# A change to a kernel

A Trainium2 kernel in raw Bass. Each change is traced through the code before it is run; then its result is given, and at the end why.

## The inputs

From the reference program:

~~~python
D_MODEL = 1024
BATCH = 1
SEQ = 512
DEPTH = 1
GRID_W = 64
CTX_LEN = 256
N_HEADS = 8
QK_NOPE_DIM = 64
QK_ROPE_DIM = 32
V_HEAD_DIM = 64
Q_LORA_RANK = 384
KV_LORA_RANK = 256
ROPE_THETA = 10000.0
CONV_DIM = 512
CONV_WIDTH = 3
D_FF = 2816
Q_BLOCK = 128
EPS = 1e-6
ATTN_DIM = N_HEADS * V_HEAD_DIM
KV_END = KV_LORA_RANK
KR_END = KV_END + QK_ROPE_DIM
Q_END = KR_END + Q_LORA_RANK
CX_END = Q_END + CONV_DIM
CB_END = CX_END + CONV_DIM
CC_END = CB_END + CONV_DIM
GA_END = CC_END + D_MODEL
GC_END = GA_END + D_MODEL
IN_COLS = GC_END
kernel_name = 'hybrid_mla_shortconv_convffn_dit_block'
_drawn_inputs = setup_inputs
def setup_inputs(seed: int = 0) -> dict:
    key = jax.random.key(seed)
    ks = jax.random.split(key, 24)
    L, D = DEPTH, D_MODEL
    def nrm(k, shape, fan_in, gain=1.0):
        return jax.random.normal(k, shape, jnp.float32) * (gain * fan_in ** -0.5)
    def norm_gain(k, shape):
        return 1.0 + 0.05 * jax.random.normal(k, shape, jnp.float32)
    def bias(k, shape):
        return 0.02 * jax.random.normal(k, shape, jnp.float32)
    return {
        'x': jax.random.normal(ks[0], (BATCH, SEQ, D), jnp.float32),
        'c': jax.random.normal(ks[1], (BATCH, D), jnp.float32),
        'ctx': jax.random.normal(ks[2], (BATCH, CTX_LEN, D), jnp.float32),
        'c_ctx': jax.random.normal(ks[3], (D,), jnp.float32),
        'w_ada': nrm(ks[4], (L, D, 6 * D), D, 0.5),
        'b_ada': bias(ks[5], (L, 6 * D)),
        'norm1_g': norm_gain(ks[6], (L, D)),
        'w_in': nrm(ks[7], (L, D, IN_COLS), D),
        'q_norm_g': norm_gain(ks[8], (L, Q_LORA_RANK)),
        'kv_norm_g': norm_gain(ks[9], (L, KV_LORA_RANK)),
        'w_uq': nrm(ks[10], (L, Q_LORA_RANK, N_HEADS * (QK_NOPE_DIM + QK_ROPE_DIM)), Q_LORA_RANK),
        'w_ukv': nrm(ks[11], (L, KV_LORA_RANK, N_HEADS * (QK_NOPE_DIM + V_HEAD_DIM)), KV_LORA_RANK),
        'conv_w': nrm(ks[12], (L, CONV_WIDTH, CONV_DIM), CONV_WIDTH),
        'conv_b': bias(ks[13], (L, CONV_DIM)),
        'w_attn_out': nrm(ks[14], (L, ATTN_DIM, D), ATTN_DIM),
        'w_conv_out': nrm(ks[15], (L, CONV_DIM, D), CONV_DIM),
        'w_o': nrm(ks[16], (L, D, D), D),
        'norm2_g': norm_gain(ks[17], (L, D)),
        'w_up': nrm(ks[18], (L, D, 2 * D_FF), D),
        'ffn_conv_w': nrm(ks[19], (L, CONV_WIDTH, 2 * D_FF), CONV_WIDTH),
        'ffn_conv_b': bias(ks[20], (L, 2 * D_FF)),
        'w_down': nrm(ks[21], (L, D_FF, D), D_FF),
        'final_g': norm_gain(ks[22], (D,)),
    }
def setup_inputs(seed=0):
    import zlib
    import numpy as np
    out = dict(_drawn_inputs(seed))
    spreads = {}
    factors = {'ctx': 8.0,
     'c_ctx': 4.159,
     'norm1_g': 3.045,
     'q_norm_g': 8.0,
     'kv_norm_g': 8.0,
     'w_uq': 4.16,
     'conv_b': 26.147,
     'norm2_g': 3.579,
     'ffn_conv_b': 8.0}
    for name, (base, spread) in spreads.items():
        noise = np.random.default_rng([zlib.crc32(name.encode()), seed]).standard_normal(out[name].shape)
        drawn = base * np.exp(spread * noise) if base else spread * noise
        out[name] = __import__('jax').numpy.asarray(drawn.astype(out[name].dtype))
    for name, factor in factors.items():
        out[name] = (out[name] * factor).astype(out[name].dtype)
    return out
~~~

## The kernel

This version passes the check below. Parts that the changes do not touch are left out, as marked.

~~~python
from contextlib import ExitStack
import numpy as np
import concourse.bass as bass
from concourse import mybir
F32 = mybir.dt.float32
F32R = mybir.dt.float32r
ACT = mybir.ActivationFunctionType
ALU = mybir.AluOpType
AX = mybir.AxisListType
P = 128
D = 1024
T = 512
C = 256
K = T + C
GRID_W = 64
HEADS = 8
NOPE, ROPE, VDIM = 64, 32, 64
QK = NOPE + ROPE
QR, KVR = 384, 256
CONV = 512
FF = 2816
# ... lines 22 to 30 left out
DT = D // P
QT, KVT, CT, FT = QR // P, KVR // P, CONV // P, FF // P
TT, CTT, KT = T // P, C // P, K // P
SCALE = float(QK) ** -0.5
SLOTS = 4
UNIT = 1024
BANK = 512
R_C, R_CC, R_BADA, R_N1, R_N2, R_FG = 0, 8, 16, 64, 72, 80
R_QG = 88
R_KVG = R_QG + QT
R_CB = R_KVG + KVT
R_CW = R_CB + CT
R_END0 = R_CW + 3 * CT
R_FW = P
R_FB = R_FW + 6 * FT
R_END = R_FB + 2 * FT
U_ADA = 0
U_Q = U_ADA + 2 * DT
U_KV = U_Q + QT
U_KR = U_KV + KVT
U_UQ = U_KR + 1
U_V = U_UQ + HEADS // 2
U_N = U_V + 1
U_CONV = U_N + 1
# ... lines 55 to 60 left out
def build(nc, x, c, ctx, c_ctx, w_ada, b_ada, norm1_g, w_in, q_norm_g, kv_norm_g, w_uq, w_ukv, conv_w,
# ... lines 62 to 64 left out
    with stack:
        def sem(name):
            return stack.enter_context(nc.semaphore(name))
        def sb(name, shape, dt=F32, scope=stack):
            return scope.enter_context(nc.sbuf_tensor(name, shape, dt))
# ... lines 70 to 74 left out
        work = sb("work", [P, 6, T])
        tab = sb("tab", [P, T])
        ident = sb("ident", [P, P])
        ones = sb("ones", [P, P])
        eps = sb("eps", [P, 1])
        prm = sb("prm", [P, R_END])
# ... lines 81 to 83 left out
        cvec = sb("cvec", [P, DT, 2])
        small = sb("small", [P, 32])
        early = ExitStack()
        xt = sb("xt", [P, KT, D], scope=early)
# ... lines 88 to 90 left out
        chi = sb("chi", [P, DT, C], F32R, scope=early)
        clo = sb("clo", [P, DT, C], F32R, scope=early)
        xnT = sb("xnT", [P, DT, K], scope=early)
        ht = sb("ht", [P, 2, K], scope=early)
        early.close()
        att = ExitStack()
        qhi = sb("qhi", [P, HEADS, T], F32R, scope=att)
        qlo = sb("qlo", [P, HEADS, T], F32R, scope=att)
# ... lines 99 to 105 stand in the diff
        ptlo = sb("ptlo", [P, KT, T], F32R, scope=att)
        ckhi = sb("ckhi", [P, KVT, K], F32R, scope=att)
        cklo = sb("cklo", [P, KVT, K], F32R, scope=att)
        khi = sb("khi", [P, 2, K], F32R, scope=att)
        klo = sb("klo", [P, 2, K], F32R, scope=att)
        vs = sb("vs", [P, KT, HEADS, 2 * VDIM], F32R, scope=att)
        pr = ExitStack()
        ckraw = sb("ckraw", [P, KVT, K], scope=pr)
# ... lines 114 to 142 left out
        ps = stack.enter_context(nc.psum_tensor("ps", [P, 8, BANK], F32))
        def wide(bank):
            return ps[:, bank:bank + 2, :].rearrange("p b n -> p (b n)")[:, 0:K]
        raw_loaded = [sem(f"raw_loaded{s}") for s in range(SLOTS)]
        w_hi, w_lo, w_used = sem("w_hi"), sem("w_lo"), sem("w_used")
        S = {}
        def s(name):
            if name not in S:
                S[name] = sem(name)
            return S[name]
        def wait(e, semaphore, value):
            if not (isinstance(value, int) and value <= 0):
                e.wait_ge(semaphore, value)
# ... lines 156 to 170 left out
        def column_tile(slot, w, c0, kt=DT):
# ... lines 172 to 183 left out
        def plain(t, slot, n=UNIT):
# ... lines 185 to 199 left out
        def split_hi(act, u, slot):
            arrived(act, u, slot)
            wait(act, w_used, u - SLOTS + 1)
            rv, hv, _ = views(u, slot)
            for n, (r, h) in enumerate(zip(rv, hv)):
                ins = nc.scalar.activation(h, r, ACT.Copy)
            ins.then_inc(w_hi, 1)
        def split_lo(e, u, slot, engine=None):
            e.wait_ge(w_hi, u + 1)
            rv, hv, lv = views(u, slot)
            for r, h, l in zip(rv, hv, lv):
                ins = (engine or nc.gpsimd).tensor_tensor(out=l, in0=r, in1=h.bitcast(F32), op=ALU.subtract)
            ins.then_inc(w_lo, 1)
# ... lines 213 to 219 left out
        def keys_ready(e, pair, part):
            if (pair, part) == (HEADS // 2 - 1, 1):
                used(e, U_N)
            else:
                e.wait_ge(s("k_ps"), 2 * pair + part + 1)
        flat = work[:].rearrange("p a n -> p (a n)")
        sqk = [flat[:, m * K:(m + 1) * K] for m in range(2)]
        def qval(h):
            return (work[:, 3, :], qtmp[:])[h % 2]
        def probs(g):
            if g % 3 < 2:
                return prob[:, g % 3, :]
            return flat[:, 2 * T:2 * T + K]
        kraw = flat[:, 2 * T + K:2 * T + 2 * K]
        def neg_max(g):
            return small[:, 14 + g % 4:15 + g % 4]
# ... lines 236 to 243 stand in the diff
            pe.matmul(o, l[0], r[0], start=start, stop=False)
            pe.matmul(o, l[0], r[1], start=False, stop=False)
            return pe.matmul(o, l[1], r[0], start=False, stop=stop)
        def project(pe, o, slot, hi, lo, kt=DT, k0=0, start=True, stop=True):
            for k in range(kt):
                last = mm3(pe, o, (tile_of(whi, slot, k0 + k), tile_of(wlo, slot, k0 + k)),
                           (hi[:, k, :], lo[:, k, :]), start and k == 0, stop and k == kt - 1)
            return last
        def x3_add(dve, d):
            dve.wait_ge(s("x3_sq"), d + 1)
            if d == 0:
                nc.vector.tensor_copy(work[:, 2, :], work[:, 0, :]).then_inc(s("x3_ssq"), 1)
            else:
                dve.wait_ge(s("x3_ssq"), d)
                nc.vector.tensor_tensor(out=work[:, 2, :], in0=work[:, 2, :], in1=work[:, d % 2, :], op=ALU.add).then_inc(s("x3_ssq"), 1)
# ... lines 259 to 268 stand in the diff
            for m in range(KVT):
                u = U_KV + m
                load(sp, u, u % SLOTS, column_tile(u % SLOTS, w_in, m * P))
            kr = raw[:, U_KR % SLOTS, 0:DT * QK].rearrange("p (k n) -> p k n", n=QK)
            load(sp, U_KR, U_KR % SLOTS, [(kr[:, k:k + 4, :], rows_of(w_in, k, k + 4, KR_END - QK, QK)) for k in (0, 4)])
            for m in range(4):
                slot = (U_UQ + m) % SLOTS
                view = raw[:, slot, 0:2 * QT * QK].rearrange("p (k h n) -> p k h n", k=QT, n=QK)
                load(sp, U_UQ + m, slot, [(view[:, :, h, :], rows_of(w_uq, 0, QT, (2 * m + h) * QK, QK)) for h in (0, 1)])
# ... lines 278 to 284 left out
            def load_ada2(n, k, g):
# ... lines 286 to 288 left out
                rows = w_ada[k * P:(k + 1) * P, :] if isinstance(k, int) else w_ada[bass.ds(k * P, P), :]
# ... lines 290 to 327 left out
            for n in range(2):
                sp.wait_ge(s("y_act"), TT * (n + 1))
                sp.wait_ge(s("y_dve"), 3 * (n + 1))
                sp.dma_start(out_v[:, :, n * 512:(n + 1) * 512], yo[:, :, n * 512:(n + 1) * 512]).then_inc(s("stored"), 16)
            sp.wait_ge(s("stored"), 32)
        @block.gpsimd
        def _(pool):
            nc.gpsimd.memset(ident[:], 0.0).then_inc(s("consts"), 1)
            nc.gpsimd.memset(ones[:], 1.0).then_inc(s("consts"), 1)
            nc.gpsimd.memset(eps[:], EPS).then_inc(s("consts"), 1)
            pool.wait_ge(s("consts"), 3)
# ... lines 339 to 356 stand in the diff
                src = kraw[h % 2 * NOPE:(h % 2 + 1) * NOPE, :]
                nc.gpsimd.tensor_scalar(khi[0:NOPE, h % 2, :], src, 1.0, None, ALU.mult).then_inc(s("k_hi"), 1)
                if h % 2 == 0:
                    pool.wait_ge(s("k_hi"), h + 1)
                    nc.gpsimd.tensor_tensor(out=klo[0:NOPE, 0, :], in0=src, in1=khi[0:NOPE, 0, :].bitcast(F32),
                                            op=ALU.subtract).then_inc(s("k_lo_even"), 1)
            def diagonals(h):
                pool.wait_ge(s("rsum"), h + 1)
                wait(pool, s("r_ps"), h)
                nc.gpsimd.tensor_tensor(out=diag.rearrange("p (t n) -> p t n", n=P), in0=ident[:].unsqueeze(1).to_broadcast([P, TT, P]),
                                        in1=inv_sum.unsqueeze(2).to_broadcast([P, TT, P]), op=ALU.mult).then_inc(s("diag"), 1)
# ... lines 368 to 392 left out
            pool.wait_ge(s("o_lo"), HEADS)
            for u in range(U_CONV + 4, U_MERGE):
                split_lo(pool, u, u % SLOTS)
            with pool.Fori(0, (U_DOWN - U_MERGE) // 4) as i:
                for n in range(4):
                    split_lo(pool, U_MERGE + 4 * i + n, n)
            with pool.Fori(0, FT // 4) as i:
                for n in range(4):
                    split_lo(pool, U_DOWN + 4 * i + n, n)
            for k in range(FT // 4 * 4, FT):
# ... lines 403 to 436 stand in the diff
                                     .rearrange("p (k n) -> p k n", n=P), ACT.Copy).then_inc(s("xT_act"), 1)
            for u in range(U_ADA, U_Q):
                split_hi(act, u, u % SLOTS)
                if u % 2 == 1 and u // 2 < KT:
                    t = u // 2
                    act.wait_ge(s(f"x_loaded{t}"), 16)
                    wait(act, s("x_ssq"), t)
                    nc.scalar.activation(ht[:].rearrange("p a n -> p (a n)")[:, 0:D], xt[:, t, :], ACT.Square,
                                         accum_out=small[:, t:t + 1]).then_inc(s("x_ssq"), 1)
                    act.wait_ge(s("x_ssq"), t + 1)
                    nc.scalar.activation(small[:, 8 + t:9 + t], small[:, t:t + 1], ACT.Sqrt, bias=eps[:, 0:1],
                                         scale=1.0 / D).then_inc(s("x_rms"), 1)
# ... lines 449 to 451 left out
            split_hi(act, U_Q + 1, (U_Q + 1) % SLOTS)
            used(act, U_Q - 1)
            nc.scalar.activation(rows1[:, 0:D], ps[0:4, 0:2, :].rearrange("p b n -> p (b n)"), ACT.Copy).then_inc(s("rows1_act"), 1)
            split_hi(act, U_Q + 2, (U_Q + 2) % SLOTS)
            act.wait_ge(s("mods1"), 8)
            for n in range(2 * DT):
                k, (lo, hi, to, g, m) = n % DT, ((0, T, hhi, 0, mod), (T, K, chi, 1, modc))[n // DT]
                nc.scalar.activation(to[:, k, :], xnT[:, k, lo:hi], ACT.Identity, bias=m[:, k:k + 1],
# ... lines 460 to 497 stand in the diff
                else:
# ... lines 499 to 516 stand in the diff
                act.wait_ge(s("pv_ps"), 2 * h + 2)
                wait(act, s("o_sum"), h)
                nc.scalar.activation(work[r, 0, :], ps[VDIM:P, 7, :], ACT.Copy).then_inc(s("o_part"), 1)
            def output_hi(h):
                r = slice((h % 2) * VDIM, (h % 2 + 1) * VDIM)
                act.wait_ge(s("o_val"), h + 1)
                nc.scalar.activation(qhi[r, h // 2 * 2, :], work[r, 1, :], ACT.Copy).then_inc(s("o_hi"), 1)
# ... lines 524 to 547 left out
            for j in range(CT):
# ... lines 549 to 556 left out
                nc.scalar.activation(y, work[:, 3 * (j % 2) + 1, :], ACT.Identity, bias=prm[:, R_CB + j:R_CB + j + 1],
                                     scale=prm[:, R_CW + CT + j:R_CW + CT + j + 1]).then_inc(s("c_mid"), 1)
# ... lines 559 to 596 left out
            for k in range(DT):
                act.wait_ge(s("h2_t"), k + 1)
                nc.scalar.activation(hhi[:, k, :], work[:, k % 2, :], ACT.Identity,
                                     bias=mod[:, 3 * DT + k:3 * DT + k + 1]).then_inc(s("h2_hi"), 1)
            def up(i, first):
                for jj in range(2):
                    j = 2 * i + jj
                    for n in range(2):
# ... lines 605 to 609 left out
                        nc.scalar.activation(work[:, 3 * jj + n, :], ps[:, 2 * jj + n, :], ACT.Identity,
                                             bias=col(prm, R_FB + n * FT + j),
                                             scale=col(prm, R_FW + 2 * FT + n * FT + j)).then_inc(s("up_mid"), 1)
# ... lines 613 to 626 left out
            for d in range(DT):
                act.wait_ge(s("x3_sum"), d + 1)
                wait(act, s("x3_ssq"), d - 1)
                nc.scalar.activation(work[:, d % 2, :], x2T[:, d, :], ACT.Square).then_inc(s("x3_sq"), 1)
                nc.scalar.activation(yT[:, d, :], x2T[:, d, :], ACT.Copy, scale=prm[:, R_FG + d:R_FG + d + 1]).then_inc(s("y_t"), 1)
            act.wait_ge(s("x3stat_ps"), 1)
            nc.scalar.activation(small[:, 0:TT], ps[:, 7, 0:TT], ACT.Sqrt, bias=eps[:, 0:1], scale=1.0 / D).then_inc(s("x3_rms"), 1)
            for d in (3, 7):
                act.wait_ge(s("x3_rinv"), 1)
                act.wait_ge(s("y_ps"), d + 1)
                for t in range(TT):
                    nc.scalar.activation(yo[:, t, d * P:(d + 1) * P], ps[:, d, t * P:(t + 1) * P], ACT.Copy,
# ... lines 639 to 646 stand in the diff
                dve.wait_ge(s("xT_ps"), t + 1)
                nc.vector.tensor_copy(xnT[:, 0:4, t * P:(t + 1) * P], ps[:, 4 + 2 * (t % 2), :]
                                      .rearrange("p (k n) -> p k n", n=P)).then_inc(s("xT_dve"), 1)
            for u in range(U_ADA, U_Q):
                split_lo(dve, u, u % SLOTS, nc.vector)
                if u % 2 == 1 and u // 2 < KT:
                    t = u // 2
                    dve.wait_ge(s("x_rms"), t + 1)
                    nc.vector.reciprocal(small[:, 24 + t:25 + t], small[:, 8 + t:9 + t]).then_inc(s("x_rinv"), 1)
                    dve.wait_ge(s("x_rinv"), t + 1)
# ... lines 657 to 665 stand in the diff
            dve.wait_ge(s("mods1"), 2)
            for n, m in enumerate((mod[:, 0:2 * DT], modc[:])):
                nc.vector.tensor_tensor(out=m, in0=cols[:, 2 + n, :], in1=m, op=ALU.add).then_inc(s("mods1"), 1)
            dve.wait_ge(s("mods1"), 4)
            for g, m in ((0, mod), (1, modc)):
                nc.vector.scalar_tensor_tensor(out=gain[:, g, :], in0=m[:, DT:2 * DT], scalar=1.0, in1=prm[:, R_N1:R_N1 + DT],
                                               op0=ALU.add, op1=ALU.mult).then_inc(s("mods1"), 2)
            for n in range(2 * DT):
                k, (lo, hi, dst, src) = n % DT, ((0, T, hlo, hhi), (T, K, clo, chi))[n // DT]
                dve.wait_ge(s("h_t"), n + 1)
                dve.wait_ge(s("h_hi"), n + 1)
                nc.vector.tensor_tensor(out=dst[:, k, :], in0=ht[:, n % 2, lo:hi], in1=src[:, k, :].bitcast(F32),
# ... lines 678 to 751 stand in the diff
                nc.vector.reciprocal(inv_sum, exp_sum(TT * h, TT)).then_inc(s("rsum"), 1)
            def output_value(h):
                r = slice((h % 2) * VDIM, (h % 2 + 1) * VDIM)
                dve.wait_ge(s("o_part"), h + 1)
                wait(dve, s("o_lo"), h)
                nc.vector.tensor_tensor(out=work[r, 1, :], in0=ps[0:VDIM, 7, :], in1=work[r, 0, :], op=ALU.add).then_inc(s("o_sum"), 1)
# ... lines 758 to 769 stand in the diff
                if g + 2 < HEADS * TT:
                    maxima(g + 2)
                if t == 2:
                    inverse(h)
                dve.wait_ge(s("pt_hi"), 2 * g + 1)
                nc.vector.tensor_tensor(out=ptlo[:, 0:4, t * P:(t + 1) * P], in0=ps[:, 4, :].rearrange("p (k n) -> p k n", n=P),
                                        in1=pthi[:, 0:4, t * P:(t + 1) * P].bitcast(F32), op=ALU.subtract).then_inc(s("pt_lo0"), 1)
# ... lines 777 to 905 left out
            nc.vector.reciprocal(small[:, 4:4 + TT], small[:, 0:TT]).then_inc(s("x3_rinv"), 1)
            dve.wait_ge(s("x3_rinv"), 1)
            inv = small[:, 4:4 + TT].unsqueeze(2).to_broadcast([P, TT, P])
            for d in (0, 1, 2, 4, 5, 6):
                dve.wait_ge(s("y_ps"), d + 1)
                nc.vector.tensor_tensor(out=yo[:, :, d * P:(d + 1) * P], in0=ps[:, d, :].rearrange("p (t n) -> p t n", n=P),
                                        in1=inv, op=ALU.mult).then_inc(s("y_dve"), 1)
# ... lines 913 to 920 stand in the diff
            for u in range(U_ADA, U_Q):
                k, half = (u - U_ADA) // 2, (u - U_ADA) % 2
                unit(u)
                for b in range(2):
                    for w in (whi, wlo):
                        last = pe.matmul(ps[:, 2 * half + b, :], chl[:, k, :], tile_of(w, u % SLOTS, b, 512),
                                         start=k == 0 and w is whi, stop=k == DT - 1 and w is wlo)
                last.then_inc(w_used, 1)
                t = u // 2
                if u % 2 == 1 and t < KT:
                    pe.wait_ge(s("x_norm"), t + 1)
                    wait(pe, s("xT_dve"), t - 1)
                    wait(pe, s("xT_act"), t - 1)
                    for m in range(DT):
# ... lines 935 to 961 stand in the diff
                if n == 0:
                    pe.wait_ge(s("h_lo"), 2 * DT)
# ... lines 964 to 980 stand in the diff
                wait(pe, s("q_nope"), h - 3)
                slot = (U_UQ + h // 2) % SLOTS
                for k in range(QT):
                    w = tuple(t[:, slot, (2 * k + h % 2) * P:(2 * k + h % 2 + 1) * P] for t in (whi, wlo))
                    last = mm3(pe, ps[:, 4 + h % 4, :], w, (cqhi[:, k, :], cqlo[:, k, :]), k == 0, k == QT - 1)
                last.then_inc(s("q_ps") if h % 2 == 0 else w_used, 1)
            def keys(pair, part):
                lo, hi = ((0, T), (T, K))[part]
                slot = U_N % SLOTS
                wait(pe, s("k_raw"), 2 * pair + part)
                wait(pe, s("o_val"), 2 * pair - 2)
                for k in range(KVT):
# ... lines 993 to 1019 stand in the diff
                    last = mm3(pe, ps[:, 2 * (g % 2) + bank, 0:hi - lo], q,
                               (khi[0:QK, h % 2, lo:hi], klo[0:QK, h % 2, lo:hi]), True, True)
                last.then_inc(s("s_ps"), 1)
            def transposes(g):
                pe.wait_ge(s("p_exp"), g + 1)
                for half, lo, hi in ((0, 0, 4), (1, 4, KT)):
                    wait(pe, s("pt_lo" if half else "pt_lo0"), g)
                    for kt in range(lo, hi):
                        last = pe.transpose(ps[:, 4 + half, (kt - lo) * P:(kt - lo + 1) * P], probs(g)[:, kt * P:(kt + 1) * P], ident[:])
                    last.then_inc(s("t_ps" if half else "t_ps0"), 1)
            def output(h, half):
# ... lines 1031 to 1033 left out
                for kt in range(KT):
                    for n, p_ in enumerate((pthi, ptlo)):
                        last = pe.matmul(ps[:, 7, q], vs[:, kt, h, :], p_[:, kt, q], start=kt == 0 and n == 0,
# ... lines 1037 to 1184 left out
    table = np.zeros((2, 2, 2, axis // 2, T), np.float32)
    for a, at in enumerate((t // GRID_W, t % GRID_W)):
        ang = (inv[:, None] * at[None, :].astype(np.float32)).astype(np.float32)
        table[0, a] = np.cos(ang)
        table[1, a, 0] = -np.sin(ang)
        table[1, a, 1] = np.sin(ang)
# ... lines 1191 to 1208 left out
~~~

## The check

Each version is built for the chip and then run in the instruction-level simulator with its race detector on. The run must end, and the outputs must be finite and agree with the reference within bounds. A version can fail by a data race, a semaphore race, a deadlock, NaN or inf, wrong values, a read of memory that it has not written, or a refusal by the build. The simulator fills memory that was never written with NaN and refuses most reads of bytes that still belong to an earlier tile.

## Change 1, to the kernel above

~~~diff
--- before.py
+++ after.py
@@ -99,7 +99,8 @@
         cq = ExitStack()
         cqhi = sb("cqhi", [P, QT, T], F32R, scope=cq)
         cqlo = sb("cqlo", [P, QT, T], F32R, scope=cq)
-        cqraw = sb("cqraw", [P, QT, T], scope=cq)
+        krot = sb("krot", [P, K], scope=cq)
+        krot2 = sb("krot2", [P, T], scope=cq)
         qtmp = sb("qtmp", [P, T], scope=cq)
         cq.close()
         pthi = sb("pthi", [P, KT, T], F32R, scope=att)
@@ -236,8 +237,12 @@
         def exp_sum(g, n=1):
             return small[:, 18 + g % 8:18 + g % 8 + n]
         inv_sum = small[:, 8:8 + TT]
+        q_rms = small[:, 4:4 + TT]
+        q_scale = small[:, 26:26 + TT]
+        def neg_bias(g):
+            return small[:, g % 4:g % 4 + 1]
         diag = work[:, 5, :]
-        G = flat[:, 0:3 * P].rearrange("p (g n) -> p g n", n=P)
+        G = flat[:, 0:4 * P].rearrange("p (g n) -> p g n", n=P)
         def tile_of(t, slot, k, n=P):
             return t[:, slot, k * n:(k + 1) * n]
         def mm3(pe, o, l, r, start, stop):
@@ -259,10 +264,32 @@
         block = stack.enter_context(nc.Block())
         @block.sync
         def _(sp):
+            def rows_to(g, r0, a, n):
+                sp.dma_start(G[r0:r0 + n, g, :], a).then_inc(s("prm_loaded" if g == 0 else "prm_ffn_loaded"), 16)
+            fw = ffn_conv_w.rearrange("k (r n) -> (k r) n", n=P)
+            small_loads = [
+                (0, R_BADA - 16, b_ada.rearrange("(r n) -> r n", n=P), 48),
+                (0, R_N1 - 16, norm1_g.rearrange("(r n) -> r n", n=P), DT),
+                (0, R_N2 - 16, norm2_g.rearrange("(r n) -> r n", n=P), DT),
+                (0, R_FG - 16, final_g.rearrange("(r n) -> r n", n=P), DT),
+                (0, R_QG - 16, q_norm_g.rearrange("(r n) -> r n", n=P), QT),
+                (0, R_KVG - 16, kv_norm_g.rearrange("(r n) -> r n", n=P), KVT),
+                (0, R_CB - 16, conv_b.rearrange("(r n) -> r n", n=P), CT),
+                (0, R_CW - 16, conv_w.rearrange("k (r n) -> (k r) n", n=P), 3 * CT),
+                (1, 0, fw[0:P, :], P),
+                (2, 0, fw[P:6 * FT, :], 6 * FT - P),
+                (2, 6 * FT - P, ffn_conv_b.rearrange("(r n) -> r n", n=P), 2 * FT)]
             for u in range(U_ADA, U_Q):
                 k, at = (u - U_ADA) // 2, (u - U_ADA) % 2 * D
                 load(sp, u, u % SLOTS, [(raw[:, u % SLOTS, n:n + 512], w_ada[k * P:(k + 1) * P, at + n:at + n + 512])
                                         for n in (0, 512)])
+                if u % 2 == 1 and u // 2 < KT:
+                    t = u // 2
+                    rows = x[t * P:(t + 1) * P, :] if t < TT else ctx[(t - TT) * P:(t - TT + 1) * P, :]
+                    sp.dma_start(xt[:, t, :], rows).then_inc(s(f"x_loaded{t}"), 16)
+                if u >= 5:
+                    rows_to(*small_loads[u - 5])
+            sp.dma_start(tab[64:P, :], rope_tab).then_inc(s("tab_loaded"), 16)
             for m in range(QT):
                 u = U_Q + m
                 load(sp, u, u % SLOTS, column_tile(u % SLOTS, w_in, KR_END + m * P))
@@ -339,18 +366,25 @@
             nc.gpsimd.affine_select(out=ident[:], in_=ident[:], compare_op=ALU.not_equal, fill=1.0, base=0,
                                     pattern=[[-1, P]], channel_multiplier=1).then_inc(s("consts"), 1)
             nc.gpsimd.memset(chl[:].bitcast(F32), 0.0).then_inc(s("chl_zero"), 1)
+            pool.wait_ge(w_lo, U_Q + 1)
+            split_lo(pool, U_Q + 1, (U_Q + 1) % SLOTS)
             pool.wait_ge(s("mods1"), 8)
             for n in range(2 * DT):
                 k, (lo, hi, g, m) = n % DT, ((0, T, 0, mod), (T, K, 1, modc))[n // DT]
                 wait(pool, s("h_lo"), n - 1)
                 nc.gpsimd.tensor_scalar(ht[:, n % 2, lo:hi], xnT[:, k, lo:hi], gain[:, g, k:k + 1],
                                         m[:, k:k + 1], ALU.mult, ALU.add).then_inc(s("h_t"), 1)
-                if n == 4:
-                    pool.wait_ge(w_lo, U_Q)
-                if n in (4, 8, 11, 14):
-                    split_lo(pool, U_Q + (4, 8, 11, 14).index(n), (U_Q + (4, 8, 11, 14).index(n)) % SLOTS)
-            for u in range(U_Q + 4, U_CONV):
+                if n in (7, 11):
+                    split_lo(pool, U_Q + 2 + (7, 11).index(n), (U_Q + 2 + (7, 11).index(n)) % SLOTS)
+            for u in range(U_Q + 4, U_V):
                 split_lo(pool, u, u % SLOTS)
+            for h in range(HEADS):
+                pool.wait_ge(s("q_hi"), h + 1)
+                nc.gpsimd.tensor_tensor(out=qlo[0:QK, h, :], in0=qval(h)[0:QK, :], in1=qhi[0:QK, h, :].bitcast(F32),
+                                        op=ALU.subtract).then_inc(s("q_lo"), 1)
+                if h in (1, 3):
+                    split_lo(pool, U_V + h // 2, (U_V + h // 2) % SLOTS)
+            pool.wait_ge(s("q_lo"), HEADS)
             def keys_split(h):
                 pool.wait_ge(s("k_raw"), h // 2 * 2 + 2)
                 wait(pool, s("s_ps"), TT * (h - 1))
@@ -403,34 +437,16 @@
                 split_lo(pool, U_DOWN + k, k % 4)
         @block.scalar
         def _(act):
-            def rows_to(g, r0, a, n):
-                act.dma_start(G[r0:r0 + n, g, :], a).then_inc(s("prm_loaded" if g == 0 else "prm_ffn_loaded"), 16)
-            rows_to(0, R_C, c.rearrange("a (r n) -> (a r) n", n=P), 8)
-            rows_to(0, R_CC, c_ctx.rearrange("(r n) -> r n", n=P), 8)
-            rows_to(0, R_BADA, b_ada.rearrange("(r n) -> r n", n=P), 48)
-            rows_to(0, R_N1, norm1_g.rearrange("(r n) -> r n", n=P), DT)
-            rows_to(0, R_N2, norm2_g.rearrange("(r n) -> r n", n=P), DT)
-            rows_to(0, R_FG, final_g.rearrange("(r n) -> r n", n=P), DT)
-            rows_to(0, R_QG, q_norm_g.rearrange("(r n) -> r n", n=P), QT)
-            rows_to(0, R_KVG, kv_norm_g.rearrange("(r n) -> r n", n=P), KVT)
-            rows_to(0, R_CB, conv_b.rearrange("(r n) -> r n", n=P), CT)
-            rows_to(0, R_CW, conv_w.rearrange("k (r n) -> (k r) n", n=P), 3 * CT)
-            for t in range(TT):
-                act.dma_start(xt[:, t, :], x[t * P:(t + 1) * P, :]).then_inc(s(f"x_loaded{t}"), 16)
-            for t in range(CTT):
-                act.dma_start(xt[:, TT + t, :], ctx[t * P:(t + 1) * P, :]).then_inc(s(f"x_loaded{TT + t}"), 16)
-            fw = ffn_conv_w.rearrange("k (r n) -> (k r) n", n=P)
-            rows_to(1, 0, fw[0:P, :], P)
-            rows_to(2, 0, fw[P:6 * FT, :], 6 * FT - P)
-            rows_to(2, 6 * FT - P, ffn_conv_b.rearrange("(r n) -> r n", n=P), 2 * FT)
-            act.dma_start(tab[64:P, :], rope_tab).then_inc(s("tab_loaded"), 16)
-            act.wait_ge(s("prm"), 1)
-            nc.scalar.activation(cvec[:].rearrange("p k s -> p s k"), prm[:, 0:2 * DT].rearrange("p (s k) -> p s k", k=DT),
+            for n, v in enumerate((c.rearrange("a (r n) -> (a r) n", n=P), c_ctx.rearrange("(r n) -> r n", n=P))):
+                act.dma_start(G[n * DT:(n + 1) * DT, 3, :], v).then_inc(s("c_loaded"), 16)
+            act.wait_ge(s("consts"), 4)
+            nc.scalar.activation(small[:, 30:31], eps[:, 0:1], ACT.Silu).then_inc(s("table"), 1)
+            act.wait_ge(s("c_ps"), 1)
+            nc.scalar.activation(cvec[:].rearrange("p k s -> p s k"), ps[:, 7, 0:2 * DT].rearrange("p (s k) -> p s k", k=DT),
                                  ACT.Silu).then_inc(s("cvec"), 1)
             act.wait_ge(s("cvec"), 1)
             act.wait_ge(s("chl_zero"), 1)
             nc.scalar.activation(chl[:, :, 0:2], cvec[:], ACT.Copy).then_inc(s("chl_hi"), 1)
-            act.wait_ge(s("consts"), 4)
             def xT_copy(t):
                 act.wait_ge(s("xT_ps"), t + 1)
                 nc.scalar.activation(xnT[:, 4:8, t * P:(t + 1) * P], ps[:, 5 + 2 * (t % 2), :]
@@ -460,38 +476,43 @@
                                      scale=gain[:, g, k:k + 1]).then_inc(s("h_hi"), 1)
                 if n == DT - 1:
                     split_hi(act, U_KV, U_KV % SLOTS)
+            def keys_raw(pair, part):
+                lo, hi = ((0, T), (T, K))[part]
+                keys_ready(act, pair, part)
+                wait(act, s("k_lo_even"), pair)
+                wait(act, s("k_lo_odd"), pair)
+                nc.scalar.activation(kraw[:, lo:hi], ps[:, 6, 0:hi - lo], ACT.Copy).then_inc(s("k_raw"), 1)
             for m in range(QT):
                 used(act, U_Q + m)
+                nc.scalar.activation(cqhi[:, m, :], ps[:, m, :], ACT.Copy, scale=prm[:, R_QG + m:R_QG + m + 1]).then_inc(s("cq_hi"), 1)
                 nc.scalar.activation(work[:, 3 + m, :], ps[:, m, :], ACT.Square).then_inc(s("p_sq"), 1)
-                nc.scalar.activation(cqraw[:, m, :], ps[:, m, :], ACT.Copy).then_inc(s("p_raw"), 1)
                 split_hi(act, U_KV + 1 + m, (U_KV + 1 + m) % SLOTS)
             act.wait_ge(s("qstat_ps"), 1)
-            nc.scalar.activation(work[:, 4, :], ps[:, 3, :], ACT.Sqrt, bias=eps[:, 0:1], scale=1.0 / QR).then_inc(s("q_rms"), 1)
+            nc.scalar.activation(q_rms, ps[:, 3, 0:TT], ACT.Sqrt, bias=eps[:, 0:1], scale=1.0 / QR).then_inc(s("q_rms"), 1)
             for m in range(KVT):
                 used(act, U_KV + m)
                 nc.scalar.activation(sqk[m], wide(4 + 2 * m), ACT.Square).then_inc(s("p_sq"), 1)
                 nc.scalar.activation(ckraw[:, m, :], wide(4 + 2 * m), ACT.Copy).then_inc(s("p_raw"), 1)
                 split_hi(act, U_UQ + 1 + m, (U_UQ + 1 + m) % SLOTS)
-                if m == 0:
-                    for mm in range(QT):
-                        act.wait_ge(s("cq_t"), mm + 1)
-                        nc.scalar.activation(cqhi[:, mm, :], cqraw[:, mm, :], ACT.Copy).then_inc(s("cq_hi"), 1)
-            split_hi(act, U_UQ + 3, (U_UQ + 3) % SLOTS)
             act.wait_ge(s("kstat_ps"), 1)
             nc.scalar.activation(sqk[1], wide(2), ACT.Sqrt, bias=eps[:, 0:1], scale=1.0 / KVR).then_inc(s("k_rms"), 1)
+            nc.scalar.activation(small[:, 31:32], eps[:, 0:1], ACT.Exp).then_inc(s("table"), 1)
+            split_hi(act, U_UQ + 3, (U_UQ + 3) % SLOTS)
             for h in range(HEADS):
                 query_ready(act, h)
                 wait(act, s("q_lo"), h - 1)
-                nc.scalar.activation(qval(h)[0:NOPE, :], ps[0:NOPE, 4 + h % 4, :], ACT.Copy, scale=SCALE).then_inc(s("q_nope"), 1)
+                nc.scalar.activation(qval(h)[0:NOPE, :], ps[0:NOPE, 4 + h % 4, :], ACT.Copy).then_inc(s("q_nope"), 1)
                 act.wait_ge(s("q_rope"), 3 * h + 3)
                 act.wait_ge(s("q_nope"), h + 1)
                 nc.scalar.activation(qhi[0:QK, h, :], qval(h)[0:QK, :], ACT.Copy).then_inc(s("q_hi"), 1)
                 if h in (1, 3):
                     split_hi(act, U_V + h // 2, (U_V + h // 2) % SLOTS)
-                if h == 3:
+                if h == 2:
                     for m in range(KVT):
                         act.wait_ge(s("ck_t"), m + 1)
                         nc.scalar.activation(ckhi[:, m, :], ckraw[:, m, :], ACT.Copy).then_inc(s("ck_hi"), 1)
+            keys_raw(0, 0)
+            keys_raw(0, 1)
             for kt in range(KT):
                 if kt < KT - 1:
                     act.wait_ge(s("v_ps"), kt + 1)
@@ -499,18 +520,10 @@
                     used(act, U_V)
                 nc.scalar.activation(vs[:, kt, :, 0:VDIM], ps[:, kt % 4, :].rearrange("p (h n) -> p h n", n=VDIM),
                                      ACT.Copy).then_inc(s("v_hi"), 1)
-            def keys_raw(pair, part):
-                lo, hi = ((0, T), (T, K))[part]
-                keys_ready(act, pair, part)
-                wait(act, s("k_lo_even"), pair)
-                wait(act, s("k_lo_odd"), pair)
-                nc.scalar.activation(kraw[:, lo:hi], ps[:, 6, 0:hi - lo], ACT.Copy).then_inc(s("k_raw"), 1)
-            keys_raw(0, 0)
-            keys_raw(0, 1)
             def exps(g):
-                act.wait_ge(s("nmax"), g + 1)
+                act.wait_ge(s("nbias"), g + 1)
                 wait(act, s("t_ps"), g - 2)
-                nc.scalar.activation(probs(g), wide(2 * (g % 2)), ACT.Exp, bias=neg_max(g), scale=1.0,
+                nc.scalar.activation(probs(g), wide(2 * (g % 2)), ACT.Exp, bias=neg_bias(g), scale=q_scale[:, g % TT:g % TT + 1],
                                      accum_out=exp_sum(g)).then_inc(s("p_exp"), 1)
             def output_part(h):
                 r = slice((h % 2) * VDIM, (h % 2 + 1) * VDIM)
@@ -639,8 +652,6 @@
                                          scale=small[:, 4 + t:5 + t]).then_inc(s("y_act"), 1)
         @block.vector
         def _(dve):
-            dve.wait_ge(s("prm_ps"), 1)
-            nc.vector.tensor_copy(prm[:, 0:R_END0], ps[:, 7, 0:R_END0]).then_inc(s("prm"), 1)
             dve.wait_ge(s("chl_hi"), 1)
             nc.vector.tensor_tensor(out=chl[:, :, 2:4], in0=cvec[:], in1=chl[:, :, 0:2].bitcast(F32), op=ALU.subtract).then_inc(s("chl_lo"), 1)
             def xT_copy(t):
@@ -657,9 +668,13 @@
                     nc.vector.tensor_scalar(xt[:, t, :], xt[:, t, :], small[:, 24 + t:25 + t], None, ALU.mult).then_inc(s("x_norm"), 1)
                 if u % 2 == 1 and 1 <= u // 2 <= KT:
                     xT_copy(u // 2 - 1)
+            split_lo(dve, U_Q, U_Q % SLOTS, nc.vector)
+            dve.wait_ge(s("prm_ps"), 1)
+            nc.vector.tensor_copy(prm[:, 2 * DT:R_END0], ps[:, 7, 0:R_END0 - 2 * DT]).then_inc(s("prm"), 1)
             used(dve, U_Q - 1)
             nc.vector.tensor_copy(rows1[:, D:2 * D], ps[0:4, 2:4, :].rearrange("p b n -> p (b n)")).then_inc(s("rows1_dve"), 1)
             dve.wait_ge(s("cols1_ps"), 1)
+            dve.wait_ge(s("prm"), 1)
             cols = ps[:, 4, 0:8 * DT].rearrange("p (m s) -> p s m", s=4)
             for n, m in enumerate((mod[:, 0:2 * DT], modc[:])):
                 nc.vector.tensor_tensor(out=m, in0=cols[:, n, :], in1=prm[:, R_BADA:R_BADA + 2 * DT], op=ALU.add).then_inc(s("mods1"), 1)
@@ -678,74 +693,74 @@
                                         op=ALU.subtract).then_inc(s("h_lo"), 1)
             dve.wait_ge(s("prm_ffn_ps"), 1)
             nc.vector.tensor_copy(prm[:, R_FW:R_END], ps[:, 7, R_FW:R_END]).then_inc(s("prm_ffn"), 1)
-            for m in range(1, QT):
-                dve.wait_ge(s("p_sq"), m + 1)
-                wait(dve, s("q_sum"), m - 1)
-                nc.vector.tensor_tensor(out=work[:, 3, :], in0=work[:, 3, :], in1=work[:, 3 + m, :], op=ALU.add).then_inc(s("q_sum"), 1)
-            dve.wait_ge(s("q_rms"), 1)
-            nc.vector.reciprocal(work[:, 5, :], work[:, 4, :]).then_inc(s("q_rinv"), 1)
-            dve.wait_ge(s("q_rinv"), 1)
-            for m in range(QT):
-                nc.vector.scalar_tensor_tensor(out=cqraw[:, m, :], in0=cqraw[:, m, :], scalar=prm[:, R_QG + m:R_QG + m + 1],
-                                               in1=work[:, 5, :], op0=ALU.mult, op1=ALU.mult).then_inc(s("cq_t"), 1)
             for m in range(QT):
                 dve.wait_ge(s("cq_hi"), m + 1)
-                nc.vector.tensor_tensor(out=cqlo[:, m, :], in0=cqraw[:, m, :], in1=cqhi[:, m, :].bitcast(F32),
-                                        op=ALU.subtract).then_inc(s("cq_lo"), 1)
+                nc.vector.scalar_tensor_tensor(out=cqlo[:, m, :], in0=ps[:, m, :], scalar=prm[:, R_QG + m:R_QG + m + 1],
+                                               in1=cqhi[:, m, :].bitcast(F32), op0=ALU.mult, op1=ALU.subtract).then_inc(s("cq_lo"), 1)
+                if m >= 1:
+                    dve.wait_ge(s("p_sq"), m + 1)
+                    wait(dve, s("q_sum"), m - 1)
+                    nc.vector.tensor_tensor(out=work[:, 3, :], in0=work[:, 3, :], in1=work[:, 3 + m, :], op=ALU.add).then_inc(s("q_sum"), 1)
+            dve.wait_ge(s("q_rms"), 1)
+            nc.vector.reciprocal(q_scale, q_rms).then_inc(s("q_rinv"), 1)
+            dve.wait_ge(s("q_rinv"), 1)
+            nc.vector.tensor_scalar(q_scale, q_scale, SCALE, None, ALU.mult).then_inc(s("q_rinv"), 1)
             dve.wait_ge(s("p_sq"), QT + 2)
             nc.vector.tensor_tensor(out=sqk[0], in0=sqk[0], in1=sqk[1], op=ALU.add).then_inc(s("k_ssq"), 1)
+            dve.wait_ge(s("k_rms"), 1)
+            nc.vector.reciprocal(sqk[0], sqk[1]).then_inc(s("k_rinv"), 1)
             used(dve, U_KR)
             dve.wait_ge(s("tab_loaded"), 16)
-            kr = work[NOPE:QK, 3:5, :].rearrange("p a n -> p (a n)")
-            tmp = work[NOPE:QK, 5, :]
+            kr, tmp = krot[NOPE:QK, :], krot2[NOPE:QK, :]
             nc.vector.tensor_tensor(out=kr[:, 0:T], in0=ps[NOPE:QK, 0, :], in1=tab[NOPE:QK, :], op=ALU.mult).then_inc(s("kr"), 1)
             nc.vector.tensor_tensor(out=tmp, in0=ps[QK:P, 0, :], in1=tab[QK:P, :], op=ALU.mult).then_inc(s("kr"), 1)
             nc.vector.tensor_copy(kr[:, T:K], ps[NOPE:QK, 1, 0:C]).then_inc(s("kr"), 1)
             dve.wait_ge(s("kr"), 3)
             nc.vector.tensor_tensor(out=kr[:, 0:T], in0=kr[:, 0:T], in1=tmp, op=ALU.add).then_inc(s("kr"), 1)
-            dve.wait_ge(s("kr"), 4)
-            for b in range(2):
-                nc.vector.tensor_copy(khi[NOPE:QK, b, :], kr[:, 0:K]).then_inc(s("kr"), 1)
-            dve.wait_ge(s("kr"), 6)
-            for b in range(2):
-                nc.vector.tensor_tensor(out=klo[NOPE:QK, b, :], in0=kr[:, 0:K], in1=khi[NOPE:QK, b, :].bitcast(F32),
+            def rotary_key_split(b):
+                dve.wait_ge(s("kr"), 4)
+                nc.vector.tensor_copy(khi[NOPE:QK, b, :], kr).then_inc(s("kr"), 1)
+                dve.wait_ge(s("kr"), 5 + 2 * b)
+                nc.vector.tensor_tensor(out=klo[NOPE:QK, b, :], in0=kr, in1=khi[NOPE:QK, b, :].bitcast(F32),
                                         op=ALU.subtract).then_inc(s("kr"), 1)
-            dve.wait_ge(s("kr"), 8)
             def value_lo(kt):
                 dve.wait_ge(s("v_hi"), kt + 1)
                 nc.vector.tensor_tensor(out=vs[:, kt, :, VDIM:], in0=ps[:, kt % 4, :].rearrange("p (h n) -> p h n", n=VDIM),
                                         in1=vs[:, kt, :, 0:VDIM].bitcast(F32), op=ALU.subtract).then_inc(s("v_lo"), 1)
+            def keys_lo(h):
+                dve.wait_ge(s("k_hi"), h + 1)
+                nc.vector.tensor_tensor(out=klo[0:NOPE, 1, :], in0=kraw[NOPE:P, :], in1=khi[0:NOPE, 1, :].bitcast(F32),
+                                        op=ALU.subtract).then_inc(s("k_lo_odd"), 1)
             for h in range(HEADS):
                 r1, r2 = work[NOPE:QK, 4, :], work[NOPE:QK, 5, :]
                 query_ready(dve, h)
                 wait(dve, s("q_rope"), 3 * h)
                 for n, (r, at) in enumerate(((r1, NOPE), (r2, QK))):
-                    nc.vector.scalar_tensor_tensor(out=r, in0=ps[at:at + ROPE, 4 + h % 4, :], scalar=SCALE, in1=tab[at:at + ROPE, :],
-                                                   op0=ALU.mult, op1=ALU.mult).then_inc(s("q_rope"), 1)
+                    nc.vector.tensor_tensor(out=r, in0=ps[at:at + ROPE, 4 + h % 4, :], in1=tab[at:at + ROPE, :],
+                                            op=ALU.mult).then_inc(s("q_rope"), 1)
                 dve.wait_ge(s("q_rope"), 3 * h + 2)
                 wait(dve, s("q_lo"), h - 1)
                 nc.vector.tensor_tensor(out=qval(h)[NOPE:QK, :], in0=r1, in1=r2, op=ALU.add).then_inc(s("q_rope"), 1)
-                dve.wait_ge(s("q_hi"), h + 1)
-                nc.vector.tensor_tensor(out=qlo[0:QK, h, :], in0=qval(h)[0:QK, :], in1=qhi[0:QK, h, :].bitcast(F32),
-                                        op=ALU.subtract).then_inc(s("q_lo"), 1)
-                if h == 1:
-                    dve.wait_ge(s("k_rms"), 1)
-                    nc.vector.reciprocal(sqk[0], sqk[1]).then_inc(s("k_rinv"), 1)
+                if h < KVT:
                     dve.wait_ge(s("k_rinv"), 1)
-                    for m in range(KVT):
-                        nc.vector.scalar_tensor_tensor(out=ckraw[:, m, :], in0=ckraw[:, m, :], scalar=prm[:, R_KVG + m:R_KVG + m + 1],
-                                                       in1=sqk[0], op0=ALU.mult, op1=ALU.mult).then_inc(s("ck_t"), 1)
-                if h == 4:
-                    for m in range(KVT):
-                        dve.wait_ge(s("ck_hi"), m + 1)
-                        nc.vector.tensor_tensor(out=cklo[:, m, :], in0=ckraw[:, m, :], in1=ckhi[:, m, :].bitcast(F32),
-                                                op=ALU.subtract).then_inc(s("ck_lo"), 1)
+                    nc.vector.scalar_tensor_tensor(out=ckraw[:, h, :], in0=ckraw[:, h, :], scalar=prm[:, R_KVG + h:R_KVG + h + 1],
+                                                   in1=sqk[0], op0=ALU.mult, op1=ALU.mult).then_inc(s("ck_t"), 1)
+                if h in (3, 4):
+                    m = h - 3
+                    dve.wait_ge(s("ck_hi"), m + 1)
+                    nc.vector.tensor_tensor(out=cklo[:, m, :], in0=ckraw[:, m, :], in1=ckhi[:, m, :].bitcast(F32),
+                                            op=ALU.subtract).then_inc(s("ck_lo"), 1)
+            for b in range(2):
+                rotary_key_split(b)
+            keys_lo(1)
             for kt in range(KT):
                 value_lo(kt)
             def maxima(g):
                 dve.wait_ge(s("s_ps"), g + 1)
                 wait(dve, s("p_exp"), g - 3)
                 nc.vector.reduce_max(neg_max(g), wide(2 * (g % 2)), AX.X, negate=True).then_inc(s("nmax"), 1)
+                dve.wait_ge(s("nmax"), g + 1)
+                nc.vector.tensor_tensor(out=neg_bias(g), in0=neg_max(g), in1=q_scale[:, g % TT:g % TT + 1], op=ALU.mult).then_inc(s("nbias"), 1)
             def inverse(h):
                 dve.wait_ge(s("p_exp"), TT * (h + 1))
                 wait(dve, s("diag"), h)
@@ -758,12 +773,7 @@
                 dve.wait_ge(s("o_sum"), h + 1)
                 dve.wait_ge(s("r_ps"), h + 1)
                 nc.vector.tensor_tensor(out=work[r, 1, :], in0=ps[r, 6, :], in1=work[r, 1, :], op=ALU.mult).then_inc(s("o_val"), 1)
-            def keys_lo(h):
-                dve.wait_ge(s("k_hi"), h + 1)
-                nc.vector.tensor_tensor(out=klo[0:NOPE, 1, :], in0=kraw[NOPE:P, :], in1=khi[0:NOPE, 1, :].bitcast(F32),
-                                        op=ALU.subtract).then_inc(s("k_lo_odd"), 1)
             maxima(0)
-            keys_lo(1)
             maxima(1)
             for g in range(HEADS * TT):
                 h, t = g // TT, g % TT
@@ -913,8 +923,8 @@
         @block.tensor
         def _(pe):
             pe.wait_ge(s("consts"), 4)
-            pe.wait_ge(s("prm_loaded"), 16 * 10)
-            pe.transpose(ps[:, 7, 0:R_END0], G[0:R_END0, 0, :], ident[0:R_END0, 0:R_END0]).then_inc(s("prm_ps"), 1)
+            pe.wait_ge(s("c_loaded"), 32)
+            pe.transpose(ps[:, 7, 0:2 * DT], G[0:2 * DT, 3, :], ident[0:2 * DT, 0:2 * DT]).then_inc(s("c_ps"), 1)
             pe.wait_ge(s("chl_lo"), 1)
             def unit(u):
                 pe.wait_ge(w_lo, u + 1)
@@ -935,27 +945,31 @@
                         last = pe.transpose(ps[:, 4 + 2 * (t % 2) + m // 4, (m % 4) * P:(m % 4 + 1) * P],
                                             xt[:, t, m * P:(m + 1) * P], ident[:])
                     last.then_inc(s("xT_ps"), 1)
+                if u == U_Q - 2:
+                    pe.wait_ge(s("prm_loaded"), 16 * 8)
+                    pe.wait_ge(s("xT_act"), KT)
+                    n = R_END0 - 2 * DT
+                    pe.transpose(ps[:, 7, 0:n], G[0:n, 0, :], ident[0:n, 0:n]).then_inc(s("prm_ps"), 1)
             pe.wait_ge(s("rows1_act"), 1)
             pe.wait_ge(s("rows1_dve"), 1)
             pe.wait_ge(s("xT_dve"), KT)
             for m in range(2 * DT):
                 last = pe.transpose(ps[:, 4, 4 * m:4 * m + 4], rows1[:, m * P:(m + 1) * P], ident[0:4, 0:4])
             last.then_inc(s("cols1_ps"), 1)
-            pe.wait_ge(s("xT_act"), KT)
+            pe.wait_ge(s("prm"), 1)
             pe.wait_ge(s("prm_ffn_loaded"), 16 * 3)
             pe.transpose(ps[:, 7, P:2 * P], G[:, 1, :], ident[:])
             n = R_END - 2 * P
             pe.transpose(ps[:, 7, 2 * P:R_END], G[0:n, 2, :], ident[0:n, 0:n]).then_inc(s("prm_ffn_ps"), 1)
-            for k in range(DT):
-                pe.wait_ge(s("h_lo"), k + 1)
-                for m in range(QT):
-                    u = U_Q + m
-                    if k == 0:
-                        unit(u)
+            for m in range(QT):
+                u = U_Q + m
+                unit(u)
+                for k in range(DT):
+                    if m == 0:
+                        pe.wait_ge(s("h_lo"), k + 1)
                     last = mm3(pe, ps[:, m, :], (tile_of(whi, u % SLOTS, k), tile_of(wlo, u % SLOTS, k)),
                                (hhi[:, k, :], hlo[:, k, :]), k == 0, k == DT - 1)
-                    if k == DT - 1:
-                        last.then_inc(w_used, 1)
+                last.then_inc(w_used, 1)
             for n, u in enumerate((U_KV, U_KV + 1, U_KR)):
                 bank = (4, 6, 0)[n]
                 unit(u)
@@ -964,17 +978,19 @@
                 if n == 1:
                     pe.wait_ge(s("prm_ffn"), 1)
                     pe.wait_ge(s("q_sum"), QT - 1)
-                    pe.matmul(ps[:, 3, :], ones[:], work[:, 3, :], start=True, stop=True).then_inc(s("qstat_ps"), 1)
+                    for t in range(TT):
+                        last = pe.matmul(ps[:, 3, t:t + 1], work[:, 3, t * P:(t + 1) * P], ones[:, 0:1], start=True, stop=True)
+                    last.then_inc(s("qstat_ps"), 1)
                 if n == 2:
-                    pe.wait_ge(s("p_raw"), QT)
+                    pe.wait_ge(s("cq_lo"), QT)
                 project(pe, ps[:, bank + 1, 0:C], u % SLOTS, chi, clo)
+                if n == 2:
+                    pe.wait_ge(s("k_ssq"), 1)
+                    pe.wait_ge(s("q_rms"), 1)
+                    pe.matmul(ps[:, 3, 0:C], ones[:], sqk[0][:, T:K], start=True, stop=True)
+                    pe.matmul(ps[:, 2, :], ones[:], sqk[0][:, 0:T], start=True, stop=True).then_inc(s("kstat_ps"), 1)
                 project(pe, ps[:, bank, :], u % SLOTS, hhi, hlo).then_inc(w_used, 1)
-            pe.wait_ge(s("k_ssq"), 1)
-            pe.wait_ge(s("q_rms"), 1)
-            pe.matmul(ps[:, 3, 0:C], ones[:], sqk[0][:, T:K], start=True, stop=True)
-            pe.matmul(ps[:, 2, :], ones[:], sqk[0][:, 0:T], start=True, stop=True).then_inc(s("kstat_ps"), 1)
-            pe.wait_ge(s("cq_lo"), QT)
-            pe.wait_ge(s("p_raw"), QT + KVT)
+            pe.wait_ge(s("p_raw"), KVT)
             for h in range(HEADS):
                 unit(U_UQ + h // 2)
                 wait(pe, s("q_rope"), 3 * (h - 3))
@@ -993,27 +1009,31 @@
                     w = tuple(t[:, slot, k * 512 + pair * P:k * 512 + (pair + 1) * P] for t in (whi, wlo))
                     last = mm3(pe, ps[:, 6, 0:hi - lo], w, (ckhi[:, k, lo:hi], cklo[:, k, lo:hi]), k == 0, k == KVT - 1)
                 last.then_inc(w_used if (pair, part) == (HEADS // 2 - 1, 1) else s("k_ps"), 1)
-            unit(U_V)
             pe.wait_ge(s("ck_lo"), KVT)
             pe.wait_ge(s("k_rms"), 1)
-            pe.wait_ge(s("kr"), 8)
-            slot = U_V % SLOTS
-            for kt in range(KT):
+            pe.wait_ge(s("kr"), 4)
+            pe.wait_ge(s("q_rope"), 3 * (HEADS - 1))
+            pe.wait_ge(s("q_nope"), HEADS - 1)
+            unit(U_N)
+            def values(kt):
+                slot = U_V % SLOTS
                 wait(pe, s("v_lo"), kt - 3)
                 for k in range(KVT):
                     last = mm3(pe, ps[:, kt % 4, :], (ckhi[:, k, kt * P:(kt + 1) * P], cklo[:, k, kt * P:(kt + 1) * P]),
                                (tile_of(whi, slot, k, 512), tile_of(wlo, slot, k, 512)), k == 0, k == KVT - 1)
                 last.then_inc(s("v_ps") if kt < KT - 1 else w_used, 1)
-            unit(U_N)
-            pe.wait_ge(s("q_lo"), HEADS - 1)
             keys(0, 0)
+            values(0)
             keys(0, 1)
+            for kt in range(1, KT):
+                values(kt)
             def scores(g):
                 h, t = g // TT, g % TT
                 wait(pe, s("p_exp"), g - 1)
                 if g == 0:
                     pe.wait_ge(s("q_lo"), HEADS)
                     pe.wait_ge(s("v_lo"), KT)
+                    pe.wait_ge(s("kr"), 8)
                 pe.wait_ge(s(("k_lo_even", "k_lo_odd")[h % 2]), h // 2 + 1)
                 q = tuple(x_[0:QK, h, t * P:(t + 1) * P] for x_ in (qhi, qlo))
                 for bank, lo, hi in ((1, T, K), (0, 0, T)):
~~~

### Trace

1. The hunks in order.
- Buffers: `cqraw` (6144 B per partition) goes; `krot` (3072 B) and `krot2` (2048 B) come, so `qtmp` moves down 1024 B.
- Helpers: `q_rms` = small 4:8, `q_scale` = small 26:30, `neg_bias` = small 0:4; `G` grows to 512 columns.
- Sync: issues the parameter, `xt` and `tab` loads.
- Pool: new places for `split_lo`; takes over `q_lo`, with units U_V and U_N inside that loop.
- Act: loads c and c_ctx only; two table warm-ups; `cqhi` straight from PSUM; `keys_raw` for pair 0 before the value copies; exp gets a scale pointer.
- DVE: late `prm` copy, `cq_lo` from PSUM, rotary key in `krot`, `k_rinv` earlier, `keys_lo(1)` earlier, `nbias`.
- PE: `c_ps`, late `prm_ps`, Q projection unit by unit, narrow `qstat`, `kstat` inside the KR unit, keys before values, with the `q_lo` wait at the keys removed.

2. Unit numbers: U_Q = 16, U_KV = 19, U_KR = 21, U_UQ = 22, U_V = 26, U_N = 27, U_CONV = 28. R_END0 = 88+3+2+4+12 = 109, R_FW = 128, R_FB = 260, R_END = 304.

3. Parameter loads. `if u >= 5: rows_to(*small_loads[u - 5])` gives u = 5..15, indices 0..10, and the list has 11 entries. Eight have g = 0, matching `16 * 8`; three match `16 * 3`. Rows of G are shifted by 16 and number 93; `prm[:, 2 * DT:R_END0]` takes 93 columns. The c rows use G column block 3, which no other load touches. Counts agree.

4. Could PE block at u = 14 on `xT_act` ≥ 6? The last xT transposes come at u = 11. Unit 14's own work is already done, so Act has what it needs for units 12 and 13. The Act call of `xT_copy` is in the left-out lines 449 to 451. The DVE copy of t = 5 stands at u = 13, which needs nothing later. No cycle appears. Bank 7 was last written by xT(5), whose Act reader is awaited; the later FFN transposes wait for `prm`.

5. `w_lo` order. DVE counts 0..16 to 17, Pool waits for `U_Q + 1` = 17, then does 17, 18 (after n = 7), 19 (after n = 11), 20..25, then 26 and 27 at h = 1 and 3. Act's `split_hi` follows the same order: 20, 21, 22, then 23, 24, 25, then 26, 27. Unit 25 needs `w_used` 22, which the KR unit supplies; kstat is issued before that and waits only for `k_ssq` and `q_rms`. No deadlock.

6. Arithmetic. `cqhi` + `cqlo` hold the raw projection times gain. `qstat` puts token sums in ps[:, 3, 0:4], one token per partition. `q_scale` = SCALE / rms. Rotation is linear, so exp(q_scale·s − q_scale·max) is the same softmax, with `g % TT` choosing the query tile. Values agree. `neg_bias(g)` is overwritten after `p_exp` ≥ g − 3, which covers exp(g − 4). Its columns do not meet `exp_sum` (18..25), `neg_max` (14..17) or `inv_sum` (8..11).

7. Banks 0..2. Act issues `cqhi[:, m, :]` with `cq_hi`, then `nc.scalar.activation(work[:, 3 + m, :], ps[:, m, :], ACT.Square)`. DVE waits only for `cq_hi` ≥ m + 1 and reads `ps[:, m, :]`. Are the Square and that DVE read ordered? The wait for `p_sq` comes after the DVE instruction and only for m ≥ 1, so both engines can read one bank and the same quadrants together. The Trainium skill's PSUM page says ScalarE-read with VectorE-read on one bank × quadrant raises a collision. Whether this simulator checks two reads is not printed. This stays a real hazard of the new code.

8. PE reuse of these banks closes: `cq_lo` ≥ 3 and, through `q_sum` ≥ 2, `p_sq` ≥ 3 precede bank 1 in the KR unit; bank 0 follows too, and bank 2 in kstat has both. Bank 3 waits for `q_rms`.

9. Early memory shared with `cqhi`. `cqhi` is now written right after `used(act, U_Q + m)`. Which early tensor lies under it depends on the left-out lines 88 to 90, so nothing is concluded.

10. Query loop. `qval(h)` is `work[:, 3, :]` for even h and `qtmp` for odd h. Pool's subtract reads `qval(h)[0:QK, :]`. Reuse at h waits for `q_lo` ≥ h − 1 on Act and on DVE, covering head h − 2. At h = 7 that means `q_lo` ≥ 6, so heads 0..5 are done. Head 6 still may be reading work row 3.

11. What next writes row 3? `kraw = flat[:, 2 * T + K:2 * T + 2 * K]` is columns 1792..2559. Row 3 is 1536..2047 and row 4 is 2048..2559. `keys_raw(0, 0)` writes `kraw[:, 0:512]`, flat 1792..2303, all partitions: columns 256..511 of row 3, where `qval(6)` lies, and the first half of row 4.

12. Is Pool's read of `qval(6)` ordered before this write? Act has passed `q_lo` ≥ 6. In `keys_raw(0, 0)` it calls `keys_ready`, which is `k_ps` ≥ 1; `wait(act, s("k_lo_even"), 0)` and its twin emit nothing. PE raises `k_ps` after `ck_lo` ≥ 2 (DVE at h = 4), `k_rms`, `kr` ≥ 4, `q_rope` ≥ 21, `q_nope` ≥ 7 and `unit(U_N)`. `unit(U_N)` needs `w_lo` ≥ 28, and Pool does that split after head 3's subtract. `k_raw` and `o_val` waits are for 0 and −2, so none is emitted.

13. Another path? Act's head 7 waits for `q_rope` ≥ 24; DVE's head 7 add waits for `q_lo` ≥ 6 again. No chain carries 7. The old text had `pe.wait_ge(s("q_lo"), HEADS - 1)` directly before `keys(0, 0)`, which is exactly this edge; the diff removes it. The surviving `pool.wait_ge(s("q_lo"), HEADS)` orders Pool's own later work, and PE's wait for 8 stands in `scores(0)`, both after the write. The read and the write are unordered.

14. The row 4 part closes: r1 of head 7 has been read once `q_rope` ≥ 24, which Act awaited. Bank 6 for keys(0, 0) closes too: heads 2 and 6 were read by `q_rope` ≥ 21 and `q_nope` ≥ 7. `qtmp` is under `ptlo`, whose first write follows scores(0) and so `q_lo` ≥ 8.

15. Rotary key: `kr` counts 4, then 5, 6, 7, 8; the waits `5 + 2 * b` are 5 and 7, and PE's wait for 8 is before the first scores. PE's wait for 4 covers the DVE reads of banks 0 and 1 before values. These close.

16. Forecast. Counts, values and slots hold. Two hazards remain: the unordered Act and DVE reads of banks 0..2, earlier but dependent on whether reads are checked; and the SBUF write of `kraw` over `qval(6)` while Pool may still read it, with no edge on any schedule. Both are races, so a report by the race detector is expected.

Verdict before the run: it fails with a data race (chance of passing: 14 in 100).

### Result

The version failed with a data race.

~~~text
PsumBankConflict: PSUM bank conflict (core 0): DVE READ(ps) and the earlier Activation READ(ps) both use PSUM bank 0, partitions 0-31, and nothing orders them: the earlier instruction is Activation instruction #62 and engine DVE is only synchronized with Activation instructions through #61.
Prior Instruction I-1083 : ACT Activation out=[dt.float32@work_set+1536:[[3072, 128], [1, 512]]] in=[dt.float32@ps_set:[[4096, 128], [1, 512]], 0, 1, 0] func=ActivationFunctionType.Square  update:S[p_sq]++1
Current Instruction I-2203 : DVE TensorScalarPtr wait:S[cq_hi]>=1 out=[dt.float32r@cqlo_set:[[1536, 128], [1, 512]]] in=[dt.float32@ps_set:[[4096, 128], [1, 512]], dt.float32@prm_set+88:[[304, 128], [1, 1]], dt.float32@cqhi_set:[[1536, 128], [1, 512]]] op0=AluOpType.mult reverse0=False op1=AluOpType.subtract reverse1=False apply_transpose=False is_tensor_scalar_addr=False is_scalar_tensor_tensor=True is_tensor_tensor_scan=False negate_second_output=False  update:S[cq_lo]++1
~~~

## Trying a fix

Step 7 found the reported conflict: I-1083 is the `Square` with `p_sq`, I-2203 the `cq_lo` instruction waiting only for `cq_hi`, on bank 0. A `p_sq` wait must precede that DVE read. Steps 10 to 13 found the other hole, `kraw` over `qval(6)`, mended by restoring PE's `q_lo` wait.

~~~diff
--- before.py
+++ after.py
@@ -696,8 +696,8 @@
             for m in range(QT):
                 dve.wait_ge(s("cq_hi"), m + 1)
+                dve.wait_ge(s("p_sq"), m + 1)
                 nc.vector.scalar_tensor_tensor(out=cqlo[:, m, :], in0=ps[:, m, :], scalar=prm[:, R_QG + m:R_QG + m + 1],
                                                in1=cqhi[:, m, :].bitcast(F32), op0=ALU.mult, op1=ALU.subtract).then_inc(s("cq_lo"), 1)
                 if m >= 1:
-                    dve.wait_ge(s("p_sq"), m + 1)
                     wait(dve, s("q_sum"), m - 1)
                     nc.vector.tensor_tensor(out=work[:, 3, :], in0=work[:, 3, :], in1=work[:, 3 + m, :], op=ALU.add).then_inc(s("q_sum"), 1)
@@ -1023,4 +1023,5 @@
                                (tile_of(whi, slot, k, 512), tile_of(wlo, slot, k, 512)), k == 0, k == KVT - 1)
                 last.then_inc(s("v_ps") if kt < KT - 1 else w_used, 1)
+            pe.wait_ge(s("q_lo"), HEADS - 1)
             keys(0, 0)
             values(0)
~~~

Act raises `p_sq` to m + 1 after its second and last read of bank m, so DVE's read now follows for m = 0, 1 and 2. `q_lo` at 7 covers head 6 before `k_ps` lets Act write `kraw`. Neither wait needs anything that stands behind it, so no deadlock is expected. The remaining risk is a later fault that the first one hid, above all one resting on left-out lines such as the early buffers' layout. Chance of passing: 83 in 100.

The patched version passed the check.

The patched version passed; it was not run on a chip. The `p_sq` wait cures the reported conflict, giving up the overlap of the Square with DVE's read of the same bank. The try's "must" is too strong: with the Square issued before the `cqhi` copy, `cq_hi` would come after both reads. The `q_lo` hunk was not tested alone and no message named its pair, so no run shows that it is needed. It also holds PE's `keys(0, 0)` matmuls; a wait in Act before `keys_raw(0, 0)` would order the pair without holding them.

## Why change 1 failed

Two engines on one PSUM bank and quadrant need an order, reads against reads included: the message and the Trainium skill's PSUM page both say so. Before the change Act alone read banks 0 to 2 at this point, copying them to `cqraw`.

The missing order can go wrong on a chip whenever the two reads overlap in time: the page measures `PSUM_COLLISION` for ScalarE-read with VectorE-read, mostly with wrong data. This kernel was not run on one.

The trace in hindsight. The forecast of a data race was right. Step 7 decided it, and its doubt whether two reads are checked is settled: they are. Steps 11 to 13 claim a second fault, `kraw` over `qval(6)`. The recount holds, and the patched version restores PE's `q_lo` wait before `keys(0, 0)`, so it lacks that fault; no run reported the pair, so it follows from the code alone. Step 13 calls Pool's wait for `q_lo` ≥ 8 surviving and places it after the write, but the change adds that wait and nothing orders it after the write; the step's conclusion does not rest on this. Step 4 rested partly on a left-out Act call, and step 9 concluded nothing because of left-out lines.

To carry over. When a change makes a second engine access a PSUM bank directly, check that it is ordered against every access by the first engine to the same bank and 32-partition quadrant, reads included, not merely against the one that produced the awaited value.
